# A change to a kernel

A Trainium2 kernel in Tile. Each change is traced through the code before it is run; then its result is given, and at the end why.

## The inputs

From the reference program:

~~~python
D_MODEL = 2048
BATCH = 1
SEQ = 256
DEPTH = 1
HEAD_DIM = 64
N_Q_HEADS = (D_MODEL // 2) // HEAD_DIM
N_KV_HEADS = N_Q_HEADS // 4
GROUP = N_Q_HEADS // N_KV_HEADS
ATTN_WIDTH = N_Q_HEADS * HEAD_DIM
KV_WIDTH = N_KV_HEADS * HEAD_DIM
CONV_WIDTH = D_MODEL // 2
CONV_K = 3
WINDOW = 128
BLOCK = 128
ROPE_THETA = 500000.0
ROT_DIM = HEAD_DIM // 4
D_FF = ((8 * D_MODEL // 3 + 255) // 256) * 256
RMS_EPS = 1e-6
ATTN_SCALE = HEAD_DIM ** -0.5
NEG_INF = -1e30
IN_WIDTHS = (CONV_WIDTH, CONV_WIDTH, CONV_WIDTH, ATTN_WIDTH, KV_WIDTH, KV_WIDTH, D_MODEL, D_MODEL)
IN_SPLITS = tuple(int(s) for s in np.cumsum(IN_WIDTHS)[:-1])
IN_TOTAL = int(sum(IN_WIDTHS))
kernel_name = "hybrid_macaron_conv_swa_gated"
_drawn_inputs = setup_inputs
def setup_inputs(seed: int = 0) -> dict:
    key = jax.random.key(seed)
    ks = jax.random.split(key, 18)
    f32 = jnp.float32
    def w(k, shape, fan_in):
        return jax.random.normal(k, shape, f32) * (fan_in ** -0.5)
    def gain(k, n):
        return 1.0 + 0.02 * jax.random.normal(k, (DEPTH, n), f32)
    return {
        "x": jax.random.normal(ks[0], (BATCH, SEQ, D_MODEL), f32),
        "g_ffn1": gain(ks[1], D_MODEL),
        "w_gu1": w(ks[2], (DEPTH, D_MODEL, 2 * D_FF), D_MODEL),
        "w_down1": w(ks[3], (DEPTH, D_FF, D_MODEL), D_FF),
        "g_mix": gain(ks[4], D_MODEL),
        "w_in": w(ks[5], (DEPTH, D_MODEL, IN_TOTAL), D_MODEL),
        "conv_w": w(ks[6], (DEPTH, CONV_K, CONV_WIDTH), CONV_K),
        "q_norm_g": gain(ks[7], HEAD_DIM),
        "k_norm_g": gain(ks[8], HEAD_DIM),
        "sinks": 0.5 * jax.random.normal(ks[9], (DEPTH, N_Q_HEADS), f32),
        "w_out_conv": w(ks[10], (DEPTH, CONV_WIDTH, D_MODEL), CONV_WIDTH),
        "w_out_attn": w(ks[11], (DEPTH, ATTN_WIDTH, D_MODEL), ATTN_WIDTH),
        "w_o": w(ks[12], (DEPTH, D_MODEL, D_MODEL), D_MODEL),
        "g_ffn2": gain(ks[13], D_MODEL),
        "w_gu2": w(ks[14], (DEPTH, D_MODEL, 2 * D_FF), D_MODEL),
        "w_down2": w(ks[15], (DEPTH, D_FF, D_MODEL), D_FF),
    }
def setup_inputs(seed=0):
    import zlib
    import numpy as np
    out = dict(_drawn_inputs(seed))
    spreads = {}
    factors = {'g_ffn1': 5.321,
     'g_mix': 3.378,
     'q_norm_g': 101.589,
     'k_norm_g': 38.704,
     'sinks': 64.0,
     'g_ffn2': 23.92}
    for name, (base, spread) in spreads.items():
        noise = np.random.default_rng([zlib.crc32(name.encode()), seed]).standard_normal(out[name].shape)
        drawn = base * np.exp(spread * noise) if base else spread * noise
        out[name] = __import__('jax').numpy.asarray(drawn.astype(out[name].dtype))
    for name, factor in factors.items():
        out[name] = (out[name] * factor).astype(out[name].dtype)
    return out
~~~

## The kernel

This version passes the check below. Lines that stand in the diff are not repeated here, as marked.

~~~python
from contextlib import ExitStack
import numpy as np
import concourse.bacc as bacc
import concourse.bass as bass
import concourse.tile as tile
from concourse import mybir
from concourse._compat import with_exitstack
from concourse.bass_utils import run_bass_kernel_spmd
from concourse.masks import make_identity
F32 = mybir.dt.float32
F32R = mybir.dt.float32r
AF = mybir.ActivationFunctionType
ALU = mybir.AluOpType
AX = mybir.AxisListType
PSUM = bass.MemoryType.PSUM
P = 128
D = 2048
S = 256
TB = S // P
NKD = D // P
DFF = 5632
HALVES = 2
FKT = DFF // P // HALVES
HD = 64
NQ = 16
NKV = 4
GRP = NQ // NKV
CW = 1024
NC8 = CW // P
CK = 3
ROT = 16
THETA = 500000.0
EPS = 1e-6
NEG = -1e30
# ... lines 35 to 51 stand in the diff
    ps_t = ctx.enter_context(tc.tile_pool(name="ps_t", bufs=2, space=PSUM))
    ps_a = ctx.enter_context(tc.tile_pool(name="ps_a", bufs=1, space=PSUM))
    gains = const.tile([P, 3, NKD], F32, name="gains")
    nc.scalar.dma_start(gains, a["gains"])
    x_res = keep.tile([P, TB, D], F32, name="x_res")
    convw = const.tile([P, NC8, CK], F32, name="convw")
    qkg = const.tile([P, 2, HD], F32, name="qkg")
    sinks = const.tile([P, NQ], F32, name="sinks")
    rope = const.tile([P, TB, 2, ROT // 2], F32, name="rope")
    warm = const.tile([P, 1], F32, name="warm")
    nc.vector.memset(warm, 0.0)
    nc.scalar.activation(warm, warm, AF.Silu)
    ident = const.tile([P, P], F32, name="ident")
# ... lines 65 to 70 stand in the diff
        out=mask[:, :P], in_=mask[:, :P], compare_op=ALU.is_gt, fill=NEG,
        base=0, pattern=[[1, P]], channel_multiplier=-1,
    )
    nc.gpsimd.affine_select(
        out=mask[:, P:], in_=mask[:, P:], compare_op=ALU.is_ge, fill=NEG,
        base=0, pattern=[[-1, P]], channel_multiplier=1,
    )
    def split(dst, src):
        nc.scalar.copy(dst[0], src)
        nc.vector.tensor_tensor(dst[1], src, dst[0].bitcast(F32), op=ALU.subtract)
    def halves(cat, k0, k1):
        return cat[:, k0:k1, 0], cat[:, k0:k1, 1]
    def transpose4(srcs, name):
        pt = ps_t.tile([P, 2, S], F32, tag="tr", name=name)
        for j in range(2):
            for t in range(TB):
                nc.tensor.transpose(
# ... lines 88 to 160 stand in the diff
        nc.scalar.activation(y, v, AF.Sqrt)
        nc.vector.reciprocal(y, y)
        nc.vector.tensor_tensor(t, y, y, op=ALU.mult)
        nc.vector.tensor_tensor(t, t, v, op=ALU.mult)
        nc.vector.tensor_scalar(t, t, -0.5, 1.5, op0=ALU.mult, op1=ALU.add)
        nc.vector.tensor_tensor(y, y, t, op=ALU.mult)
        return y
    class Norm:
        def __init__(self, which):
            self.which = which
            self.h = keep.tile([P, NKD, 2, S], F32R, tag="h", name=f"h{which}")
            self.rows = keep.tile([P, S], F32, tag="rows", name=f"rows{which}")
        def part(self, k, src):
            g = gains[:, self.which, k:k + 1]
            nc.scalar.activation(self.h[:, k, 0], src, AF.Copy, scale=g)
# ... lines 176 to 185 stand in the diff
            self.dram = xT
# ... lines 187 to 215 stand in the diff
            self.ssq = small.tile([P, TB, ND], F32, name="ssq")
        def stats(self, n):
            for t in range(TB):
                junk = work.tile([P, NCH], F32, tag="fold", name="junk")
                nc.scalar.activation(
# ... lines 221 to 295 stand in the diff
        QW = TB * NH * HD
        qall = mix.tile([P, 3, QW], F32, tag="mA", name="qall")
        qk = qall[:, 0].rearrange("p (t h d) -> p t h d", t=TB, h=NH)
        qn = qall[:, 1].rearrange("p (t h d) -> p t h d", t=TB, h=NH)
        qT = qall[:, 2].rearrange("p (i s) -> p i s", s=S)
# ... lines 301 to 329 stand in the diff
        def qk_rope(t):
            cos = rope[:, t, 0].unsqueeze(1).broadcast_to([P, NH, HR])
# ... lines 332 to 352 stand in the diff
                self.n, self.h, self.KB = n, h, n + 1
            def scores(self, b):
                n, h, K = self.n, self.h, self.KB * P
                i, half = divmod(h, 2)
                rows = slice(half * HD, (half + 1) * HD)
                per = GRP // self.KB
                if b == 0:
                    self.pr = mix.tile([P, GRP, K], F32, tag="pr", name="pr", bufs=2)
                sc = ps_a.tile([P, per, K], F32, tag="sc", name="sc")
                for j in range(per):
                    nc.tensor.matmul(
                        sc[:, j], qT[rows, i * GRP + b * per + j, n * P:(n + 1) * P],
                        qT[rows, NQ // 2 + i, :K], start=True, stop=True,
                    )
                nc.vector.scalar_tensor_tensor(
                    self.pr[:, b * per:(b + 1) * per], sc, SCALE,
# ... lines 369 to 392 stand in the diff
                self.pT = []
                for b in range(self.KB):
                    pt = ps_t.tile([P, GRP, P], F32, tag="tr", name="pp")
# ... lines 396 to 402 stand in the diff
                i, half = divmod(h, 2)
                if half == 0:
                    box["po"] = ps_a.tile([P, GRP * P], F32, tag="po", name="po")
                po = box["po"]
                for b in range(self.KB):
                    nc.tensor.matmul(
                        po[half * HD:(half + 1) * HD], v_sb[:, n - self.KB + 1 + b, h * HD:(h + 1) * HD],
                        self.pT[b], start=(b == 0), stop=(b == self.KB - 1),
                    )
                if half == 1:
# ... lines 413 to 488 stand in the diff
    arr["xT"] = np.ascontiguousarray(f["x"][0].T.reshape(NKD, P, S).transpose(1, 0, 2))
    def pair(c0, c1, width):
        return np.concatenate([np.r_[c0 + c:c0 + c + P, c1 + c:c1 + c + P] for c in range(0, width, P)])
    gu = pair(0, DFF, DFF)
    for i in (1, 2):
        arr[f"w_gu{i}"] = _column_blocks(f[f"w_gu{i}"][0][:, gu])
        wd = f[f"w_down{i}"][0].reshape(HALVES, FKT * P, D)
        arr[f"w_down{i}"] = np.stack([_token_blocks(wd[h]) for h in range(HALVES)])
    order = np.array([(2 * i + half) * GRP + j for i in range(NKV // 2) for j in range(GRP) for half in range(2)])
    heads = (order[:, None] * HD + np.arange(HD)).reshape(-1)
    q0 = 3 * CW
    g0 = q0 + NQ * HD + 2 * NKV * HD
    w_in = f["w_in"][0]
    arr["w_qkv"] = _token_blocks(w_in[:, np.concatenate([q0 + heads, np.arange(q0 + NQ * HD, g0)])])
    cols = [pair(0, 2 * CW, CW), np.arange(CW, 2 * CW)]
# ... lines 504 to 511 stand in the diff
    )
    arr["convw"] = np.ascontiguousarray(f["conv_w"][0].reshape(CK, NC8, P).transpose(2, 1, 0))
    qkg = np.concatenate([f["q_norm_g"], f["k_norm_g"]])
    arr["qkg"] = np.ascontiguousarray(np.broadcast_to(qkg, (P, 2, HD)))
    arr["sinks"] = np.ascontiguousarray(np.broadcast_to(f["sinks"], (P, NQ)))
    f32 = np.float32
    inv = f32(1.0) / (f32(THETA) ** (np.arange(0, ROT, 2, dtype=f32) / f32(ROT)))
    ang = np.arange(S, dtype=f32)[:, None] * inv[None, :]
    rope = np.stack([np.cos(ang), np.sin(ang)], axis=1).astype(f32)
    arr["rope"] = np.ascontiguousarray(rope.reshape(TB, P, 2, ROT // 2).transpose(1, 0, 2, 3))
    return arr
def kernel(**inputs):
    arrays = _layout(inputs)
    nc = bacc.Bacc("TRN2", target_bir_lowering=False, num_devices=1)
    aps = {
        n: nc.dram_tensor(f"in_{n}", v.shape, mybir.dt.from_np(v.dtype), kind="ExternalInput").ap()
        for n, v in arrays.items()
# ... lines 529 to 534 stand in the diff
~~~

## The check

Each version is built for the chip and then run in the instruction-level simulator with its race detector on. The run must end, and the outputs must be finite and agree with the reference within bounds. A version can fail by a data race, a semaphore race, a deadlock, NaN or inf, wrong values, a read of memory that it has not written, or a refusal by the build. The simulator fills memory that was never written with NaN and refuses most reads of bytes that still belong to an earlier tile. Tile gives a tile its slot at its first write; tiles of one tag take their slots in the order in which the code first writes them, while other ready work may be reordered; a deadlock over slots is found when the kernel is built. The race detector takes semaphore waits and drains, with what follows from them, as order. Queue order serves between TensorE's matmuls and transposes, except in the row-tile case below; on another engine it does not order a compute instruction's write after an earlier compute instruction's read, whatever the distance. It also counts as data races, when nothing orders them, two engines on one PSUM bank and 32-partition quadrant, reads included; two matmuls from different row tiles of one tiling mode into one bank and quadrant; and two Pool instructions in which different Q7 cores both read or both write the same 16 partitions, the cores being counted from each operand's start partition. A wait on an engine's compute instruction covers its earlier compute instructions. Most reads of SBUF or PSUM bytes last written under another tensor's name are refused, padding included.

## Change 1, to the kernel above

~~~diff
--- before.py
+++ after.py
@@ -35,17 +35,18 @@
 SCALE = HD ** -0.5
 NCH = 512
 ND = D // NCH
-KG = 4
-RAW = KG * NCH
+RAW = 4 * NCH
 SUB = 2 * NCH
-UNITS = SUB // P
+BUFS = 3
+WAKE = 8
+REST = 6
 @with_exitstack
 def hybrid_layer(ctx: ExitStack, tc: tile.TileContext, a: dict, out: bass.AP):
     nc = tc.nc
     const = ctx.enter_context(tc.tile_pool(name="const", bufs=1))
     keep = ctx.enter_context(tc.tile_pool(name="keep", bufs=1))
-    wraw = ctx.enter_context(tc.tile_pool(name="wraw", bufs=3))
-    wsplit = ctx.enter_context(tc.tile_pool(name="wsplit", bufs=3))
+    wraw = ctx.enter_context(tc.tile_pool(name="wraw", bufs=BUFS))
+    wsplit = ctx.enter_context(tc.tile_pool(name="wsplit", bufs=BUFS))
     work = ctx.enter_context(tc.tile_pool(name="work", bufs=2))
     small = ctx.enter_context(tc.tile_pool(name="small", bufs=2))
     ps_mm = ctx.enter_context(tc.tile_pool(name="ps_mm", bufs=2, space=PSUM))
@@ -65,6 +66,9 @@
     make_identity(nc, ident)
     ones = const.tile([P, P], F32, name="ones")
     nc.gpsimd.memset(ones, 1.0)
+    wake = ps_t.tile([P, NCH], F32, tag="tr", name="wake")
+    for _ in range(WAKE):
+        nc.tensor.matmul(wake[:, :P], ones, ident, start=True, stop=True)
     mask = const.tile([P, 2 * P], F32, name="mask")
     nc.gpsimd.memset(mask, 0.0)
     nc.gpsimd.affine_select(
@@ -88,73 +92,100 @@
                     pt[:, j, t * P:(t + 1) * P], srcs[t][:, j * P:(j + 1) * P], ident
                 )
         return pt
-    pending = []
-    def drain(n=1):
-        for _ in range(min(n, len(pending))):
-            pending.pop(0)()
-    def split_weights(raw, n):
-        hi = wsplit.tile([P, SUB], F32R, tag="hi", name="hi")
-        lo = wsplit.tile([P, SUB], F32R, tag="lo", name="lo")
-        split((hi[:, :n], lo[:, :n]), raw)
-        return hi, lo
-    def by_token(x, kts, dram, name):
+    pending, posts = [], []
+    def run(queue, n=1):
+        for _ in range(min(n, len(queue))):
+            queue.pop(0)()
+    class Feed:
+        def __init__(self):
+            self.groups, self.parts = [], []
+            self.fetched = self.split = self.taken = 0
+            self.raw, self.ready = {}, {}
+        def add(self, dram, width, cuts=None, on_fetch=None, on_split=None):
+            for c0 in range(0, width, RAW):
+                n = min(RAW, width - c0)
+                g, o, ws, whole = len(self.groups), 0, [], not cuts
+                while o < n:
+                    w = cuts.pop(0) if cuts else min(SUB, n - o)
+                    ws.append(w)
+                    self.parts.append((g, o, w, c0 + o, on_split))
+                    o += w
+                self.groups.append((dram[:, c0:c0 + n], c0, [n] if whole else ws, on_fetch))
+        def fetch(self, upto):
+            while self.fetched < min(upto, len(self.groups)):
+                g = self.fetched
+                self.fetched += 1
+                dram, c0, ws, hook = self.groups[g]
+                raw = wraw.tile([P, RAW], F32, tag="raw", name="raw")
+                o = 0
+                for w in ws:
+                    nc.sync.dma_start(raw[:, o:o + w], dram[:, o:o + w])
+                    if hook:
+                        hook(c0 + o, w)
+                    o += w
+                self.raw[g] = raw
+        def take(self):
+            while self.split < min(self.taken + BUFS, len(self.parts)):
+                i = self.split
+                self.split += 1
+                g, o, w, col, hook = self.parts[i]
+                self.fetch(g + BUFS)
+                hi = wsplit.tile([P, SUB], F32R, tag="hi", name="hi")
+                lo = wsplit.tile([P, SUB], F32R, tag="lo", name="lo")
+                split((hi[:, :w], lo[:, :w]), self.raw[g][:, o:o + w])
+                if hook:
+                    hook(col, w)
+                self.ready[i] = hi, lo, w
+            self.taken += 1
+            run(posts, 1 if len(posts) < 5 else 3)
+            return self.ready.pop(self.taken - 1)
+    feed = Feed()
+    def by_token(x, kts, name, *steps):
         ps = ps_mm.tile([P, TB, NCH], F32, tag="mm", name=name)
-        for k0 in range(0, kts, KG):
-            n = min(KG, kts - k0)
-            raw = wraw.tile([P, RAW], F32, tag="raw", name="raw")
-            nc.sync.dma_start(raw[:, :n * NCH], dram[:, k0 * NCH:(k0 + n) * NCH])
-            for s in range(0, n * NCH, SUB):
-                w = min(SUB, n * NCH - s)
-                hi, lo = split_weights(raw[:, s:s + w], w)
-                for t in range(TB):
-                    ts = slice(t * P, (t + 1) * P)
-                    for j in range(w // NCH):
-                        k = k0 + s // NCH + j
-                        js = slice(j * NCH, (j + 1) * NCH)
-                        nc.tensor.matmul(ps[:, t], x[:, k, 0, ts], hi[:, js], start=k == 0, stop=False)
-                        nc.tensor.matmul(ps[:, t], x[:, k, 0, ts], lo[:, js], start=False, stop=False)
-                        nc.tensor.matmul(ps[:, t], x[:, k, 1, ts], hi[:, js], start=False, stop=k == kts - 1)
-                drain()
-        return ps
-    def by_column(x, kts, groups, name, before=None):
+        k0 = 0
+        while k0 < kts:
+            hi, lo, w = feed.take()
+            nk = w // NCH
+            for t in range(TB):
+                ts = slice(t * P, (t + 1) * P)
+                for j in range(nk):
+                    k = k0 + j
+                    js = slice(j * NCH, (j + 1) * NCH)
+                    nc.tensor.matmul(ps[:, t], x[:, k, 0, ts], hi[:, js], start=k == 0, stop=False)
+                    nc.tensor.matmul(ps[:, t], x[:, k, 0, ts], lo[:, js], start=False, stop=False)
+                    nc.tensor.matmul(ps[:, t], x[:, k, 1, ts], hi[:, js], start=False, stop=k == kts - 1)
+            k0 += nk
+            run(pending)
+        posts.extend(lambda f=f: f(ps) for f in steps)
+    def by_column(x, kts, name, *steps):
         ps = ps_mm.tile([P, 2, NCH], F32, tag="mm", name=name)
-        for group in groups:
-            raw = wraw.tile([P, RAW], F32, tag="raw", name="raw")
-            units = []
-            for dram, blocks, k0, nk in group:
-                o = len(units) * P
-                for b in blocks:
-                    units += [(b, k) for k in range(k0, k0 + nk)]
-                nc.sync.dma_start(raw[:, o:len(units) * P], dram)
-            if before:
-                before(group)
-            for u0 in range(0, len(units), UNITS):
-                us = units[u0:u0 + UNITS]
-                hi, lo = split_weights(raw[:, u0 * P:(u0 + len(us)) * P], len(us) * P)
-                for j, (b, k) in enumerate(us):
-                    js = slice(j * P, (j + 1) * P)
+        k0 = 0
+        while k0 < kts:
+            hi, lo, w = feed.take()
+            nk = w // (2 * P)
+            for k in range(k0, k0 + nk):
+                for b in range(2):
+                    o = (2 * (k - k0) + b) * P
+                    whi, wlo = hi[:, o:o + P], lo[:, o:o + P]
+                    both = x[:, k].rearrange("p h s -> p (h s)")
                     last = k == kts - 1
                     if last:
-                        nc.tensor.matmul(ps[:, b, :S], lo[:, js], x[:, k, 0], start=False, stop=False)
-                    nc.tensor.matmul(
-                        ps[:, b], hi[:, js], x[:, k].rearrange("p h s -> p (h s)"), start=k == 0, stop=last
-                    )
+                        nc.tensor.matmul(ps[:, b, :S], wlo, x[:, k, 0], start=False, stop=False)
+                    nc.tensor.matmul(ps[:, b], whi, both, start=k == 0, stop=last)
                     if not last:
-                        nc.tensor.matmul(ps[:, b, :S], lo[:, js], x[:, k, 0], start=False, stop=False)
-                drain()
-        t = work.tile([P, 2, S], F32, tag="fold", name=f"{name}_t")
-        nc.scalar.copy(t, ps[:, :, S:])
-        s = work.tile([P, 2, S], F32, tag="sum", name=f"{name}_s", bufs=4)
-        nc.vector.tensor_tensor(s, ps[:, :, :S], t, op=ALU.add)
-        return s
-    def whole(w, b0):
-        return [[(w[b0 + b], (b,), 0, NKD)] for b in range(2)]
-    def abreast(w, b0, sizes):
-        res, k0 = [], 0
-        for nk in sizes:
-            res.append([(w[b0 + b, :, k0 * P:(k0 + nk) * P], (b,), k0, nk) for b in range(2)])
+                        nc.tensor.matmul(ps[:, b, :S], wlo, x[:, k, 0], start=False, stop=False)
             k0 += nk
-        return res
+            run(pending)
+        box = []
+        def fold():
+            t = work.tile([P, 2, S], F32, tag="fold", name=f"{name}_t")
+            nc.scalar.copy(t, ps[:, :, S:])
+            s = work.tile([P, 2, S], F32, tag="sum", name=f"{name}_s", bufs=4)
+            nc.vector.tensor_tensor(s, ps[:, :, :S], t, op=ALU.add)
+            box.append(s)
+            steps[0](s)
+        posts.append(fold)
+        posts.extend(lambda f=f: f(box[0]) for f in steps[1:])
     def rsqrt(v, shape, name):
         y = small.tile(shape, F32, name=f"{name}_y")
         t = small.tile(shape, F32, name=f"{name}_t")
@@ -176,10 +207,24 @@
             nc.vector.scalar_tensor_tensor(
                 self.h[:, k, 1], src, g, self.h[:, k, 0].bitcast(F32), op0=ALU.mult, op1=ALU.subtract
             )
-        def scaled(self, s):
-            nc.vector.tensor_tensor(
+        def scaled(self, s, engine=nc.vector):
+            assert self.spread_done
+            engine.tensor_tensor(
                 s, s, self.rows.unsqueeze(1).broadcast_to([P, 2, S]), op=ALU.mult
             )
+        def finish(self, ssq):
+            v = small.tile([P, TB], F32, name="var")
+            nc.vector.tensor_scalar(v, ssq, 1.0 / D, EPS, op0=ALU.mult, op1=ALU.add)
+            self.rstd = rsqrt(v, [P, TB], "rs")
+            self.diag = small.tile([P, TB, P], F32, name="diag", bufs=1)
+            for t in range(TB):
+                nc.vector.tensor_scalar(self.diag[:, t], ident, self.rstd[:, t:t + 1], None, op0=ALU.mult)
+        def spread(self):
+            pt = ps_t.tile([P, 2, S], F32, tag="tr", name="spread")
+            for t in range(TB):
+                nc.tensor.matmul(pt[:, 0, t * P:(t + 1) * P], ones, self.diag[:, t], start=True, stop=True)
+            nc.scalar.copy(self.rows, pt[:, 0])
+            self.spread_done = True
     class NormOfColumns(Norm):
         def __init__(self, which, xT, pool):
             super().__init__(which)
@@ -187,29 +232,27 @@
             self.xT = pool.tile([P, NKD, S], F32, name="xT")
             self.sq = pool.tile([P, 4, S], F32, name="sq")
             self.acc = pool.tile([P, 4, S], F32, name="acc")
-        def load(self, k0, nk):
-            nc.scalar.dma_start(self.xT[:, k0:k0 + nk], self.dram[:, k0:k0 + nk])
-            for k in range(k0, k0 + nk):
+        def fetch(self, col, w):
+            ks = slice(col // (2 * P), (col + w) // (2 * P))
+            nc.sync.dma_start(self.xT[:, ks], self.dram[:, ks])
+        def parts(self, col, w):
+            for k in range(col // (2 * P), (col + w) // (2 * P)):
                 self.part(k, self.xT[:, k])
         def stats(self, c):
             x = self.xT[:, 4 * c:4 * c + 4]
             nc.scalar.activation(self.sq if c else self.acc, x, AF.Square)
             if c:
                 nc.gpsimd.tensor_tensor(self.acc, self.acc, self.sq, op=ALU.add)
-        def finish(self):
+        def sums(self):
             nc.vector.tensor_tensor(self.acc[:, :2], self.acc[:, :2], self.acc[:, 2:], op=ALU.add)
             nc.vector.tensor_tensor(self.acc[:, 0], self.acc[:, 0], self.acc[:, 1], op=ALU.add)
-            pt = ps_t.tile([P, 2, S], F32, tag="tr", name="ssq")
-            nc.tensor.matmul(pt[:, 0], ones, self.acc[:, 0], start=True, stop=True)
-            v = self.sq[:, 0]
-            nc.vector.tensor_scalar(v, pt[:, 0], 1.0 / D, EPS, op0=ALU.mult, op1=ALU.add)
-            y, t = self.rows, self.sq[:, 1]
-            nc.scalar.activation(y, v, AF.Sqrt)
-            nc.vector.reciprocal(y, y)
-            nc.vector.tensor_tensor(t, y, y, op=ALU.mult)
-            nc.vector.tensor_tensor(t, t, v, op=ALU.mult)
-            nc.vector.tensor_scalar(t, t, -0.5, 1.5, op0=ALU.mult, op1=ALU.add)
-            nc.vector.tensor_tensor(y, y, t, op=ALU.mult)
+        def total(self):
+            pt = ps_t.tile([P, TB], F32, tag="tr", name="ssq")
+            for t in range(TB):
+                nc.tensor.matmul(
+                    pt[:, t:t + 1], self.acc[:, 0, t * P:(t + 1) * P], ones[:, :1], start=True, stop=True
+                )
+            self.finish(pt)
     class NormOfTokens(Norm):
         def __init__(self, which):
             super().__init__(which)
@@ -221,75 +264,98 @@
                     junk, x_res[:, t, n * NCH:(n + 1) * NCH], AF.Square,
                     accum_out=self.ssq[:, t, n:n + 1],
                 )
-        def turn(self, n):
-            for c in range(2):
-                col = n * NCH + c * 2 * P
-                pt = transpose4([x_res[:, t, col:col + 2 * P] for t in range(TB)], "xt")
-                for j in range(2):
-                    self.part(col // P + j, pt[:, j])
-        def finish(self):
-            v = small.tile([P, TB], F32, name="var")
-            nc.vector.tensor_reduce(v, self.ssq, axis=AX.X, op=ALU.add)
-            nc.vector.tensor_scalar(v, v, 1.0 / D, EPS, op0=ALU.mult, op1=ALU.add)
-            self.rstd = rsqrt(v, [P, TB], "rs")
-            self.diag = small.tile([P, TB, P], F32, name="diag", bufs=1)
-            for t in range(TB):
-                nc.vector.tensor_scalar(self.diag[:, t], ident, self.rstd[:, t:t + 1], None, op0=ALU.mult)
-        def spread(self):
-            pt = ps_t.tile([P, 2, S], F32, tag="tr", name="spread")
-            for t in range(TB):
-                nc.tensor.matmul(pt[:, 0, t * P:(t + 1) * P], ones, self.diag[:, t], start=True, stop=True)
-            nc.scalar.copy(self.rows, pt[:, 0])
-    def ffn(norm, w_gu, w_down, fpool, first, after):
+        def total(self):
+            ssq = small.tile([P, TB], F32, name="ssqs")
+            nc.vector.tensor_reduce(ssq, self.ssq, axis=AX.X, op=ALU.add)
+            self.finish(ssq)
+        def turn(self, c):
+            col = c * 2 * P
+            pt = transpose4([x_res[:, t, col:col + 2 * P] for t in range(TB)], "xt")
+            for j in range(2):
+                self.part(2 * c + j, pt[:, j])
+    def add_ffn(w_gu, w_down, first=None):
         for half in range(HALVES):
+            for c in range(FKT):
+                w, hooks = w_gu[half * FKT + c], {}
+                if first and half == 0 and c == 0:
+                    ks = (1, 1, 2, 2, 2, 2, 2, 2, 2)
+                    hooks = dict(cuts=[k * 2 * P for k in ks], on_fetch=first.fetch, on_split=first.parts)
+                if first and half == 0 and c == 1:
+                    hooks = dict(cuts=[k * 2 * P for k in (2, 2, 4)])
+                feed.add(w, NKD * 2 * P, **hooks)
+            for n in range(ND):
+                feed.add(w_down[half, n], FKT * NCH)
+    def add_mixer():
+        for n in range(3):
+            feed.add(a["w_qkv"][n], NKD * NCH)
+        for n in range(NC8 + NC8 // 2):
+            feed.add(a["w_mix"][n], NKD * 2 * P)
+        for c in range(NKD // 2):
+            for b, w in enumerate((a["w_oc"], a["w_oa"])):
+                feed.add(a["w_mix"][NC8 + NC8 // 2 + 2 * c + b], NKD * 2 * P)
+                feed.add(w[c], NC8 * 2 * P)
+        for n in range(ND):
+            feed.add(a["w_o"][n], NKD * NCH)
+    def ffn(norm, fpool, first, after, late=()):
+        for half in range(HALVES):
+            last = half == HALVES - 1
             act = fpool.tile([P, FKT, 2, S], F32R, tag="act", name="act")
-            def gated(c, s, act=act):
-                norm.scaled(s)
-                sg = work.tile([P, S], F32, tag="sg", name="sg")
-                nc.scalar.activation(sg, s[:, 0], AF.Silu)
-                nc.vector.tensor_tensor(sg, s[:, 1], sg, op=ALU.mult)
-                split((act[:, c, 0], act[:, c, 1]), sg)
-            c0 = first(gated) if half == 0 else 0
+            def gated(c, act=act):
+                def gate(s):
+                    sg = work.tile([P, S], F32, tag="sg", name="sg")
+                    nc.scalar.activation(sg, s[:, 0], AF.Silu)
+                    nc.vector.tensor_tensor(s[:, 0], s[:, 1], sg, op=ALU.mult)
+                def parts(s):
+                    split((act[:, c, 0], act[:, c, 1]), s[:, 0])
+                return norm.scaled, gate, parts
+            c0 = first(gated) if first and half == 0 else 0
             for c in range(c0, FKT):
-                gated(c, by_column(norm.h, NKD, whole(w_gu, 2 * (half * FKT + c)), "gu"))
+                steps = gated(c)
+                if half == 0 and c == 0:
+                    steps = (lambda s: None, *steps)
+                by_column(norm.h, NKD, "gu", *steps, *(late.pop(0) for _ in late[:1]))
             for n in range(ND):
-                ps = by_token(act, FKT, w_down[half, n], "dn")
-                xs = x_res[:, :, n * NCH:(n + 1) * NCH]
-                nc.vector.scalar_tensor_tensor(xs, ps, 0.5, xs, op0=ALU.mult, op1=ALU.add)
-                if half == HALVES - 1:
-                    after(n)
+                def add(ps, n=n, last=last):
+                    for t in range(TB):
+                        xs = x_res[:, t, n * NCH:(n + 1) * NCH]
+                        nc.vector.scalar_tensor_tensor(xs, ps[:, t], 0.5, xs, op0=ALU.mult, op1=ALU.add)
+                    if last:
+                        after(n)
+                by_token(act, FKT, "dn", add)
     box = {}
     def into(which):
         def after(n):
             if n == 0:
                 box[which] = NormOfTokens(which)
             nm = box[which]
-            nm.stats(n)
-            pending.append(lambda: nm.turn(n))
+            pending.extend((lambda: None, lambda: nm.turn(2 * n), lambda: nm.turn(2 * n + 1)))
             if n == ND - 1:
-                nm.finish()
-                pending.append(nm.spread)
+                pending.extend((nm.total, nm.spread))
+            posts.insert(0, lambda: nm.stats(n))
         return after
     with tc.tile_pool(name="ffn1", bufs=1) as fpool:
         norm1 = NormOfColumns(0, a["xT"], fpool)
+        add_ffn(a["w_gu1"], a["w_down1"], norm1)
         def start1(gated):
-            sizes = (1, 1, 2, 4, 4, 4)
-            def before(group):
-                norm1.load(group[0][2], group[0][3])
-            s0 = by_column(norm1.h, NKD, abreast(a["w_gu1"], 0, sizes), "gu", before)
+            kept = []
+            by_column(norm1.h, NKD, "gu", kept.append)
             pending.extend(lambda c=c: norm1.stats(c) for c in range(4))
-            s1 = by_column(norm1.h, NKD, whole(a["w_gu1"], 2), "gu")
-            s2 = by_column(norm1.h, NKD, whole(a["w_gu1"], 4), "gu")
-            norm1.finish()
-            for c, s in enumerate((s0, s1, s2)):
-                gated(c, s)
-            for n in range(ND):
-                cols = slice(n * NCH, (n + 1) * NCH)
-                nc.sync.dma_start(x_res[:, :, cols], a["x"][:, cols].rearrange("(t p) d -> p t d", p=P))
-            for tile_, name in ((convw, "convw"), (qkg, "qkg"), (sinks, "sinks"), (rope, "rope")):
-                nc.sync.dma_start(tile_, a[name])
+            pending.extend((lambda: None, norm1.sums, norm1.total, norm1.spread))
+            for _ in range(2):
+                by_column(norm1.h, NKD, "gu", kept.append)
+            for c in range(3):
+                posts.extend(lambda c=c, f=f: f(kept[c]) for f in gated(c))
             return 3
-        ffn(norm1, a["w_gu1"], a["w_down1"], fpool, start1, into(1))
+        add_mixer()
+        add_ffn(a["w_gu2"], a["w_down2"])
+        def fetch_x(n):
+            cols = slice(n * NCH, (n + 1) * NCH)
+            nc.sync.dma_start(x_res[:, :, cols], a["x"][:, cols].rearrange("(t p) d -> p t d", p=P))
+        def fetch_consts():
+            for dst, name in ((convw, "convw"), (qkg, "qkg"), (sinks, "sinks"), (rope, "rope")):
+                nc.sync.dma_start(dst, a[name])
+        late = [lambda _, n=n: fetch_x(n) for n in range(ND)] + [lambda _: fetch_consts()]
+        ffn(norm1, fpool, start1, into(1), late)
     norm2 = box[1]
     with tc.tile_pool(name="mix", bufs=1) as mix:
         NH = NQ + NKV
@@ -301,29 +367,33 @@
         qk_ssq = mix.tile([P, TB, NH], F32, name="qk_ssq")
         v_sb = mix.tile([P, TB, NKV * HD], F32, name="v_sb")
         for c in range(3):
-            ps = by_token(norm2.h, NKD, a["w_qkv"][c], "qkv")
             w = NCH if c < 2 else NKV * HD
             h0, nh = c * 8, w // HD
-            for t in range(TB):
-                r = norm2.rstd[:, t:t + 1]
-                nc.scalar.activation(
-                    qk[:, t, h0:h0 + nh].rearrange("p h d -> p (h d)"), ps[:, t, :w], AF.Copy, scale=r
-                )
-                if c == 2:
-                    nc.scalar.activation(v_sb[:, t], ps[:, t, w:], AF.Copy, scale=r)
+            def take(ps, c=c, w=w, h0=h0, nh=nh):
+                for t in range(TB):
+                    r = norm2.rstd[:, t:t + 1]
+                    nc.scalar.activation(
+                        qk[:, t, h0:h0 + nh].rearrange("p h d -> p (h d)"), ps[:, t, :w], AF.Copy, scale=r
+                    )
+                    if c == 2:
+                        nc.scalar.activation(v_sb[:, t], ps[:, t, w:], AF.Copy, scale=r)
+            by_token(norm2.h, NKD, "qkv", take)
         HR = ROT // 2
-        def qk_stats():
-            for t in range(TB):
-                nc.scalar.activation(qn[:, t], qk[:, t], AF.Square)
-                nc.vector.tensor_reduce(qk_ssq[:, t], qn[:, t], axis=AX.X, op=ALU.add)
+        def qk_stats(t):
+            nc.scalar.activation(qn[:, t], qk[:, t], AF.Square)
+            nc.vector.tensor_reduce(qk_ssq[:, t], qn[:, t], axis=AX.X, op=ALU.add)
+        def qk_rstd():
             nc.vector.tensor_scalar(qk_ssq, qk_ssq, 1.0 / HD, EPS, op0=ALU.mult, op1=ALU.add)
             box["q_rs"] = rsqrt(qk_ssq, [P, TB, NH], "qrs")
+            for t in range(TB):
+                qk_norm(t)
+                qk_rope(t)
         def qk_norm(t):
-            nc.vector.tensor_tensor(
+            nc.gpsimd.tensor_tensor(
                 qk[:, t], qk[:, t], box["q_rs"][:, t].unsqueeze(2).broadcast_to([P, NH, HD]), op=ALU.mult
             )
             for b, (h0, h1) in enumerate(((0, NQ), (NQ, NH))):
-                nc.vector.tensor_tensor(
+                nc.gpsimd.tensor_tensor(
                     qn[:, t, h0:h1], qk[:, t, h0:h1],
                     qkg[:, b].unsqueeze(1).broadcast_to([P, h1 - h0, HD]), op=ALU.mult,
                 )
@@ -332,21 +402,19 @@
             sin = rope[:, t, 1].unsqueeze(1).broadcast_to([P, NH, HR])
             x1, x2 = qn[:, t, :, :HR], qn[:, t, :, HR:ROT]
             ra = qk[:, t].rearrange("p h (z d) -> p z h d", d=HR)
-            nc.vector.tensor_tensor(ra[:, 0], x1, cos, op=ALU.mult)
-            nc.vector.tensor_tensor(ra[:, 1], x2, sin, op=ALU.mult)
-            nc.vector.tensor_tensor(ra[:, 2], x2, cos, op=ALU.mult)
-            nc.vector.tensor_tensor(ra[:, 3], x1, sin, op=ALU.mult)
-            nc.vector.tensor_tensor(x1, ra[:, 0], ra[:, 1], op=ALU.subtract)
-            nc.vector.tensor_tensor(x2, ra[:, 2], ra[:, 3], op=ALU.add)
+            nc.gpsimd.tensor_tensor(ra[:, 0], x1, cos, op=ALU.mult)
+            nc.gpsimd.tensor_tensor(ra[:, 1], x2, sin, op=ALU.mult)
+            nc.gpsimd.tensor_tensor(ra[:, 2], x2, cos, op=ALU.mult)
+            nc.gpsimd.tensor_tensor(ra[:, 3], x1, sin, op=ALU.mult)
+            nc.gpsimd.tensor_tensor(x1, ra[:, 0], ra[:, 1], op=ALU.subtract)
+            nc.gpsimd.tensor_tensor(x2, ra[:, 2], ra[:, 3], op=ALU.add)
         def turn_q(i):
             pt = transpose4(
                 [qn[:, t, 4 * i:4 * i + 4].rearrange("p h d -> p (h d)") for t in range(TB)], "qp"
             )
             nc.scalar.copy(qT[:, 2 * i:2 * i + 2], pt)
-        pending.append(qk_stats)
-        for f in (qk_norm, qk_rope):
-            pending.extend(lambda t=t, f=f: f(t) for t in range(TB))
-        pending.extend(lambda i=i: turn_q(i) for i in (4, 0, 1, 2, 3))
+        todo = [[lambda t=t: qk_stats(t)] for t in range(TB)] + [[qk_rstd]] + [[]] * REST
+        todo += [[lambda i=i: turn_q(i)] for i in (4, 0, 1, 2, 3)]
         y = mix.tile([P, NC8, 2, S], F32R, name="y")
         class Attend:
             def __init__(self, n, h):
@@ -369,24 +437,26 @@
                     mask[:, 2 * P - K:].unsqueeze(1).broadcast_to([P, per, K]),
                     op0=ALU.mult, op1=ALU.add,
                 )
-            def softmax(self):
-                K, pr, sk = self.KB * P, self.pr, sinks[:, self.h * GRP:(self.h + 1) * GRP]
-                mx = small.tile([P, GRP], F32, name="mx")
+            def peak(self):
+                pr, sk = self.pr, sinks[:, self.h * GRP:(self.h + 1) * GRP]
+                self.mx = mx = small.tile([P, GRP], F32, name="mx")
                 nc.vector.tensor_reduce(mx, pr, axis=AX.X, op=ALU.max)
                 nc.vector.tensor_tensor(mx, mx, sk, op=ALU.max)
-                neg = small.tile([P, GRP], F32, name="neg")
-                nc.vector.tensor_scalar(neg, mx, -1.0, None, op0=ALU.mult)
+                self.neg = small.tile([P, GRP], F32, name="neg")
+                nc.vector.tensor_scalar(self.neg, mx, -1.0, None, op0=ALU.mult)
+                self.es = small.tile([P, GRP], F32, name="es")
+                nc.vector.tensor_tensor(self.es, sk, mx, op=ALU.subtract)
+            def softmax(self):
+                K, pr, neg, es = self.KB * P, self.pr, self.neg, self.es
                 den = small.tile([P, GRP], F32, name="den")
                 for j in range(GRP):
                     nc.scalar.activation(
                         pr[:, j], pr[:, j], AF.Exp, bias=neg[:, j:j + 1], accum_out=den[:, j:j + 1]
                     )
-                es = small.tile([P, GRP], F32, name="es")
-                nc.vector.tensor_tensor(es, sk, mx, op=ALU.subtract)
                 nc.scalar.activation(es, es, AF.Exp)
                 nc.vector.tensor_tensor(den, den, es, op=ALU.add)
                 nc.vector.reciprocal(den, den)
-                nc.vector.tensor_tensor(
+                nc.gpsimd.tensor_tensor(
                     pr, pr, den.unsqueeze(2).broadcast_to([P, GRP, K]), op=ALU.mult
                 )
             def turn(self):
@@ -396,7 +466,7 @@
                     for j in range(GRP):
                         nc.tensor.transpose(pt[:, j], self.pr[:, j, b * P:(b + 1) * P], ident)
                     pT = work.tile([P, GRP * P], F32, tag="pT", name="pT", bufs=4)
-                    nc.vector.tensor_copy(pT, pt.rearrange("p j q -> p (j q)"))
+                    nc.scalar.copy(pT, pt.rearrange("p j q -> p (j q)"))
                     self.pT.append(pT)
             def values(self):
                 n, h = self.n, self.h
@@ -413,76 +483,90 @@
                     qs = slice(n * P, (n + 1) * P)
                     split([y[:, i * GRP:(i + 1) * GRP, z, qs] for z in range(2)],
                           po.rearrange("p (j q) -> p j q", q=P))
-        units = [Attend(n, h) for n in range(TB) for h in range(NKV)]
-        for j in range(len(units) + 2):
-            if j < len(units):
-                u = units[j]
-                for b in range(u.KB):
-                    last = b == u.KB - 1
-                    pending.append(lambda u=u, b=b, last=last: (u.scores(b), last and u.softmax()))
-            if 0 <= j - 1 < len(units):
-                pending.append(units[j - 1].turn)
-            if 0 <= j - 2 < len(units):
-                pending.append(units[j - 2].values)
+        slot = len(todo)
+        for n in range(TB):
+            for h in range(NKV):
+                u = Attend(n, h)
+                steps = [lambda u=u, b=b: u.scores(b) for b in range(u.KB)] + [u.peak, u.softmax]
+                steps += [lambda: None] * 2 + [u.turn, lambda: None, u.values]
+                for z, f in enumerate(steps):
+                    while slot + z >= len(todo):
+                        todo.append([])
+                    todo[slot + z].append(f)
+                slot += 3
+        queue_all = [lambda fs=fs: [f() for f in fs] for fs in todo]
         uT = mix.tile([P, NC8, S + CK - 1], F32, name="uT")
         nc.vector.memset(uT[:, :, :CK - 1], 0.0)
         cv = mix.tile([P, NC8, 2, S], F32R, name="cv")
         for c in range(NC8):
-            s = by_column(norm2.h, NKD, whole(a["w_mix"], 2 * c), "xc")
-            norm2.scaled(s)
-            nc.vector.tensor_tensor(uT[:, c, CK - 1:], s[:, 0], s[:, 1], op=ALU.mult)
+            def gate(s, c=c):
+                norm2.scaled(s, nc.gpsimd)
+                nc.gpsimd.tensor_tensor(uT[:, c, CK - 1:], s[:, 0], s[:, 1], op=ALU.mult)
+                if c == 0:
+                    pending.extend(queue_all)
+            by_column(norm2.h, NKD, "xc", gate)
         for c in range(NC8 // 2):
-            s = by_column(norm2.h, NKD, whole(a["w_mix"], 2 * NC8 + 2 * c), "bg")
-            norm2.scaled(s)
-            ct = work.tile([P, 2, S], F32, tag="fold", name="ct")
-            for j in range(2):
-                k = 2 * c + j
+            conv = []
+            def taps(s, j, c=c, conv=conv):
+                if j == 0:
+                    norm2.scaled(s)
+                    conv.append(work.tile([P, 2, S], F32, tag="fold", name="conv"))
+                ct, k = conv[0], 2 * c + j
                 nc.vector.tensor_scalar(ct[:, j], uT[:, k, 0:S], convw[:, k, 0:1], None, op0=ALU.mult)
                 for z in range(1, CK):
                     nc.vector.scalar_tensor_tensor(
                         ct[:, j], uT[:, k, z:z + S], convw[:, k, z:z + 1], ct[:, j],
                         op0=ALU.mult, op1=ALU.add,
                     )
-            nc.vector.tensor_tensor(ct, s, ct, op=ALU.mult)
-            split(halves(cv, 2 * c, 2 * c + 2), ct)
-        drain(len(pending))
-        m = mix.tile([P, NKD, 2, S], F32R, tag="mA", name="m")
+            def merge(s, c=c, conv=conv):
+                nc.vector.tensor_tensor(s, s, conv[0], op=ALU.mult)
+            def parts(s, c=c):
+                split(halves(cv, 2 * c, 2 * c + 2), s)
+            by_column(norm2.h, NKD, "bg", lambda s, f=taps: f(s, 0), lambda s, f=taps: f(s, 1), merge, parts)
+        m = None
         for c in range(NKD // 2):
             part = []
-            for b, (act, w) in enumerate(((cv, a["w_oc"]), (y, a["w_oa"]))):
-                g = by_column(norm2.h, NKD, whole(a["w_mix"], 3 * NC8 + 4 * c + 2 * b), "gate")
-                norm2.scaled(g)
-                nc.scalar.activation(g, g, AF.Sigmoid)
-                s = by_column(act, NC8, [[(w[c], (0, 1), 0, NC8)]], "yo")
-                nc.vector.tensor_tensor(g, s, g, op=ALU.mult)
-                part.append(g)
-            nc.vector.tensor_tensor(part[0], part[0], part[1], op=ALU.add)
-            split(halves(m, 2 * c, 2 * c + 2), part[0])
+            for act in (cv, y):
+                def sigmoid(s):
+                    nc.scalar.activation(s, s, AF.Sigmoid)
+                by_column(norm2.h, NKD, "gate", norm2.scaled, sigmoid, part.append)
+                if act is y and c == 0:
+                    run(pending, len(pending))
+                    m = mix.tile([P, NKD, 2, S], F32R, tag="mA", name="m")
+                def weigh(s, part=part):
+                    nc.vector.tensor_tensor(s, s, part[-1], op=ALU.mult)
+                    part[-1] = s
+                    if len(part) == 2:
+                        nc.vector.tensor_tensor(s, s, part[0], op=ALU.add)
+                def parts(s, c=c):
+                    split(halves(m, 2 * c, 2 * c + 2), s)
+                by_column(act, NC8, "yo", weigh, *((parts,) if act is y else ()))
         after = into(2)
         for n in range(ND):
-            ps = by_token(m, NKD, a["w_o"][n], "o")
-            xs = x_res[:, :, n * NCH:(n + 1) * NCH]
-            nc.vector.tensor_tensor(xs, ps, xs, op=ALU.add)
-            after(n)
+            def add(ps, n=n):
+                for t in range(TB):
+                    xs = x_res[:, t, n * NCH:(n + 1) * NCH]
+                    nc.vector.tensor_tensor(xs, ps[:, t], xs, op=ALU.add)
+                after(n)
+            by_token(m, NKD, "o", add)
     norm3 = box[2]
     def store(n):
+        queue = nc.sync if n == ND - 1 else nc.gpsimd
         for t in range(TB):
-            nc.sync.dma_start(
+            queue.dma_start(
                 out[t * P:(t + 1) * P, n * NCH:(n + 1) * NCH], x_res[:, t, n * NCH:(n + 1) * NCH]
             )
     with tc.tile_pool(name="ffn2", bufs=1) as fpool:
-        def start3(gated):
-            gated(0, by_column(norm3.h, NKD, abreast(a["w_gu2"], 0, (4, 4, 4, 4)), "gu"))
-            return 1
-        ffn(norm3, a["w_gu2"], a["w_down2"], fpool, start3, store)
+        ffn(norm3, fpool, None, store)
+        run(posts, len(posts))
 def _token_blocks(w):
     k = w.shape[0]
     w = w.reshape(k // P, P, -1, NCH).transpose(2, 1, 0, 3)
     return np.ascontiguousarray(w).reshape(-1, P, k // P * NCH)
-def _column_blocks(w, per=1):
+def _column_blocks(w):
     k = w.shape[0]
-    w = w.reshape(k // P, P, -1, per, P).transpose(2, 1, 3, 0, 4)
-    return np.ascontiguousarray(w).reshape(-1, P, per * k)
+    w = w.reshape(k // P, P, -1, 2 * P).transpose(2, 1, 0, 3)
+    return np.ascontiguousarray(w).reshape(-1, P, k // P * 2 * P)
 def _layout(inputs):
     f = {n: np.asarray(v) for n, v in inputs.items()}
     arr = {"x": f["x"][0]}
@@ -504,8 +588,8 @@
     for n in range(0, D, 2 * P):
         cols += [np.arange(g0 + n, g0 + n + 2 * P), np.arange(g0 + D + n, g0 + D + n + 2 * P)]
     arr["w_mix"] = _column_blocks(w_in[:, np.concatenate(cols)])
-    arr["w_oc"] = _column_blocks(f["w_out_conv"][0], 2)
-    arr["w_oa"] = _column_blocks(f["w_out_attn"][0][heads], 2)
+    arr["w_oc"] = _column_blocks(f["w_out_conv"][0])
+    arr["w_oa"] = _column_blocks(f["w_out_attn"][0][heads])
     arr["w_o"] = _token_blocks(f["w_o"][0])
     arr["gains"] = np.ascontiguousarray(
         np.stack([f[g][0] for g in ("g_ffn1", "g_mix", "g_ffn2")]).reshape(3, NKD, P).transpose(2, 0, 1)
@@ -529,6 +613,7 @@
     }
     out = nc.dram_tensor("out_x", (S, D), F32, kind="ExternalOutput").ap()
     with tile.TileContext(nc) as tc:
-        hybrid_layer(tc, aps, out)
+        with tc.manual_schedule():
+            hybrid_layer(tc, aps, out)
     r = run_bass_kernel_spmd(nc, [{f"in_{n}": v for n, v in arrays.items()}], core_ids=[0])
     return r.results[0]["out_x"].reshape(1, S, D)
~~~

### Trace

1. The diff, in order.
 - Constants: `BUFS = 3` for wraw and wsplit, `WAKE`, `REST`; `KG` and `UNITS` go.
 - `wake`: a "tr" PSUM tile, eight matmuls.
 - `Feed`, `pending`, `posts`: fetches, splits and evacuations move in code order; tags raw, hi, lo, mm, fold, sum.
 - Norm classes: shared `finish`/`spread`, new `total`, x blocks fetched on `nc.sync`.
 - `ffn`, `add_ffn`, `add_mixer`: feed order; late x and constant loads.
 - Attention: `peak` split off, work moved to gpsimd and ACT, steps spaced in `todo`.
 - Conv, gates, `m`, output: work becomes posts.
 - `_column_blocks`: 256-wide blocks.
 - `manual_schedule`: each engine keeps code order.

2. Layout. `pair` puts 128 gate columns beside 128 up columns, and `_column_blocks` stores 256 columns per k tile. The use is `o = (2 * (k - k0) + b) * P`, which matches. w_mix now has 8 xc blocks, 4 bg blocks, then alternating gates. `add_mixer` takes n = 0..11, then `2 * c + b` after 12, each followed by w_oc or w_oa. Consumption has the same order: xc, bg, gate/yo for cv, gate/yo for y.

3. Feed slots. Part i of group g calls `self.fetch(g + BUFS)`, so groups g..g+2 exist. Group g+2 takes the slot of g-1, whose splits are all emitted. Parts run to `taken + BUFS`, so part taken+2 reuses the hi/lo slot of taken-1, whose matmuls precede this `take`. No wait points forward.

4. Cuts. 1+1+2+2+2 = 8 k tiles is 2048 columns, and 4 × 2 is the second group: nine parts. Block 1 has cuts 512, 512, 1024, then `cuts` is empty and two SUB parts follow: five parts. Hook `parts` writes h[k] at split time, before that part's matmuls.

5. Norm 1. Block 0 ends with posts [fold0]. Block 1 runs fold0 and, after its five parts, stats 0..3 and a no-op. Block 2 runs fold1, sums, total, spread. The matmul in `total` has lhsT acc [128,128] and one column of ones, giving tokens on partitions; the second `start=True` clears bits, not data. Does `assert self.spread_done` hold? The first `scaled` is a post in block 3, after spread.

6. Post backlog against mm (2 slots) and sum (4). After block 2 the queue holds fold2 and nine steps, 10 in all. Block 3's takes run 3, 3, 1, 1, leaving gate2 and parts2; four more join. Block 4 runs 3, 1, 1, 1 and empties it. ps4 reuses ps2's slot, and fold2 ran in block 3; ps5 needs fold1's successor fold3, run in block 4's first take. Blocks 0, 1, 2 keep three sum tiles, fold3 takes the fourth, and fold4 comes after parts0 in the FIFO. Steady state is three or four posts for four takes.

7. Could the down product read `act` before it is written? The last block leaves fold, gate, parts; they run at takes 1, 2, 3 of the first `by_token`, whose part 11 holds k = 20, 21. The second half's act is first written after all readers of the first. x_res loads run as late posts in blocks 4 to 8, before any add.

8. Norm 2. `add(3)` runs at take 1 of the first qkv product. Pending then gives no-op, turn(6), turn(7), total, spread after parts 1 to 5; part 7 reads k = 12, 13 and part 8 reads 14, 15. stats(3) is inserted first and runs at take 2, before total. rstd exists before `take` of c = 0, a post in the next product.

9. Norm 3 is tighter, as the gu block has only four parts of four k. Turn(6) follows part 2, turn(7) follows part 3, and part 4 reads 12..15: written just in time. Total follows part 4, spread follows part 1 of block 1. Here steps begin with `lambda s: None`, so scaled is the second post, run at take 2, after spread. That extra no-op closes the assert. norm3.h reuses norm2.h's slot only after the gates.

10. Attention queue. `todo` has 2+1+6+5 = 14 entries, units begin at 14, 17, ..., 35, and the last step is at 43: 44 entries. They are added at take 1 of xc block 1; 7×4 + 4×4 = 44 parts remain in xc and bg. The last qkv `take` runs in xc block 0, so qk and v_sb are complete.

11. Attention slots. pr has two buffers: unit u with two key blocks turns at 3u+6, the entry in which unit u+2 first writes pr. Does it wait on a later instruction? Entries are filled in unit order, so `turn` of u comes first. neg and es live one entry past peak while units are three apart. pT needs at most four; po is split at half 1 before its next write. sc holds 512 floats, one bank, and its DVE read separates the row tiles of successive units. PSUM is 4 + 2 + 2 = 8 banks.

12. Engines. The operands newly on gpsimd (s, rows, qk, qn, rope, pr, den) are all in SBUF and start at partition 0, so the cores keep their partitions; the Trainium skill's PSUM page forbids Pool only PSUM, and sc, po, pt stay on DVE and ACT. In `part`, ACT for j = 1 and DVE for j = 0 read one bank; Tile serializes two engines within a tensor's bank.

13. Mixing posts. bg has four posts for four takes; conv takes the fold slot after t, and merge precedes the next conv. The last `parts` of cv runs at take 4 of the first gate, before yo. Gate leaves three posts, yo has two takes, so append and fold remain for the next four takes: s2 is read by the fourth tile's weigh before its slot recurs. `m` is allocated after `run(pending, len(pending))`, so qall's readers are emitted. m's last parts run at take 3 of the first o product, before part 8.

14. `wake` is written and never read; ones and ident have writers above it. The last add and store are run by `run(posts, len(posts))`. The body of `manual_schedule` is not printed.

15. Nothing found fails. The riskiest access is norm3.h for k = 12..15, closed by turn(6) and turn(7) being popped after parts 2 and 3. The remaining doubt is the manual schedule and unprinted lines. The forecast is that the version passes.

Verdict before the run: it passes the check (chance of passing: 85 in 100).

### Result

The version passed the check.

## Why change 1 passed

A near version read memory that it had not written, or went out of bounds:

~~~text
RuntimeError: Attempt to read data for sbuf tensor rows2_10366 (id: 1444) accessed memory that's potentially conflicting with
  - rows1_5377 (line 204, id: 752)
~~~

From that version to this one (the hunks that bear on the fault; 9 others are left out):

~~~diff
--- before.py
+++ after.py
@@ -210,7 +209,21 @@
             )
         def scaled(self, s, engine=nc.vector):
+            assert self.spread_done
             engine.tensor_tensor(
                 s, s, self.rows.unsqueeze(1).broadcast_to([P, 2, S]), op=ALU.mult
             )
+        def finish(self, ssq):
+            v = small.tile([P, TB], F32, name="var")
+            nc.vector.tensor_scalar(v, ssq, 1.0 / D, EPS, op0=ALU.mult, op1=ALU.add)
+            self.rstd = rsqrt(v, [P, TB], "rs")
+            self.diag = small.tile([P, TB, P], F32, name="diag", bufs=1)
+            for t in range(TB):
+                nc.vector.tensor_scalar(self.diag[:, t], ident, self.rstd[:, t:t + 1], None, op0=ALU.mult)
+        def spread(self):
+            pt = ps_t.tile([P, 2, S], F32, tag="tr", name="spread")
+            for t in range(TB):
+                nc.tensor.matmul(pt[:, 0, t * P:(t + 1) * P], ones, self.diag[:, t], start=True, stop=True)
+            nc.scalar.copy(self.rows, pt[:, 0])
+            self.spread_done = True
     class NormOfColumns(Norm):
         def __init__(self, which, xT, pool):
@@ -309,23 +311,26 @@
             c0 = first(gated) if first and half == 0 else 0
             for c in range(c0, FKT):
-                by_column(norm.h, NKD, "gu", *gated(c))
+                steps = gated(c)
+                if half == 0 and c == 0:
+                    steps = (lambda s: None, *steps)
+                by_column(norm.h, NKD, "gu", *steps, *(late.pop(0) for _ in late[:1]))
             for n in range(ND):
-                def add(ps, n=n):
+                def add(ps, n=n, last=last):
                     for t in range(TB):
                         xs = x_res[:, t, n * NCH:(n + 1) * NCH]
                         nc.vector.scalar_tensor_tensor(xs, ps[:, t], 0.5, xs, op0=ALU.mult, op1=ALU.add)
-                by_token(act, FKT, "dn", add, *(after(n) if last else ()))
+                    if last:
+                        after(n)
+                by_token(act, FKT, "dn", add)
     box = {}
     def into(which):
         def after(n):
-            def stats(_):
-                if n == 0:
-                    box[which] = NormOfTokens(which)
-                nm = box[which]
-                pending.extend(lambda c=c: nm.turn(c) for c in (2 * n, 2 * n + 1))
-                if n == ND - 1:
-                    pending.extend((nm.finish, nm.spread))
-                nm.stats(n)
-            return (stats,)
+            if n == 0:
+                box[which] = NormOfTokens(which)
+            nm = box[which]
+            pending.extend((lambda: None, lambda: nm.turn(2 * n), lambda: nm.turn(2 * n + 1)))
+            if n == ND - 1:
+                pending.extend((nm.total, nm.spread))
+            posts.insert(0, lambda: nm.stats(n))
         return after
     with tc.tile_pool(name="ffn1", bufs=1) as fpool:
~~~

The tightest place is `rows` of norm3 at the start of the last ffn. Its first block has four parts. `add` for n = 3 runs at take 1 and queues a no-op, `turn(6)`, `turn(7)`, `total` and `spread`. The first four run after parts 1 to 4, and `spread` runs only after part 1 of block 1. But `fold` of block 0 runs in block 1's first take and calls `steps[0](s)` at once. `steps = (lambda s: None, *steps)` makes that call empty, so `scaled` becomes the next post, at take 2, after `nc.scalar.copy(self.rows, pt[:, 0])`. `assert self.spread_done` guards the order during tracing.

The near version passed `*gated(c)` directly, so `scaled` ran inside that fold. Its `stats` post queued the turns at take 2, without a no-op, so `spread` fell at the same place, after part 1 of block 1. `scaled` was therefore emitted before the only write of `rows2`. The message names `rows2` over bytes of `rows1`, which shares tag "rows" in the one-buffer `keep`. Only `scaled` reads `rows2`; that the read was block 0's is likely, since the message names no instruction.

The deciding rule comes from the message and the check: most reads of bytes still held by an earlier tile are refused, and this one was. By the code order, a chip would multiply by stale norm factors (not run).

The trace in hindsight. Step 9 decided it: the no-op called inside `fold` at take 1, `spread` after part 1 of block 1, `scaled` at take 2; the recount agrees. Step 15 ranks `norm3.h` for k = 12..15 as riskiest, yet the near version's turns also follow parts 2 and 3; its failure was in `rows`.

Step 12 is incomplete: "The operands newly on gpsimd (s, rows, qk, qn, rope, pr, den)" leaves out `uT`, `qkg` and `box["q_rs"]`. Step 7 is off by one: the four `fetch_x` posts run in blocks 4 to 7, and the late post of block 8 is `fetch_consts`; its conclusion, before any add, holds. No other false step was found.

The pass settles, for the simulator only, the doubts of steps 14 and 15 about the unprinted body of `manual_schedule` and the omitted lines. It shows nothing about the chip.

To carry over. When evacuation steps and their producers move into separate queues popped at different points, lay out take by take which call comes first at the shortest block, including a step called directly inside another post, here `steps[0](s)` in `fold`.
